# A change to a kernel

A Trainium2 kernel in raw Bass. Each change is traced through the code before it is run; then its result is given, and at the end why.

## The inputs

From the reference program:

~~~python
D_MODEL = 1024
BATCH = 1
SEQ = 512
DEPTH = 2
N_GROUPS = 4
GROUP_WIDTH = D_MODEL // N_GROUPS
D_MIX = N_GROUPS * GROUP_WIDTH
HEAD_DIM = 64
N_HEADS_G = GROUP_WIDTH // HEAD_DIM
RWKV_LORA = 32
RWKV_DECAY_SCALE = math.exp(-0.5)
RWKV_LNX_EPS = 64e-5
RWKV_IN = 3 * GROUP_WIDTH + 2 * RWKV_LORA
RWKV_COLS = RWKV_IN + GROUP_WIDTH
BRANCH_COLS = 4 * GROUP_WIDTH
W_IN_COLS = RWKV_COLS + 3 * BRANCH_COLS
CONV_WIDTH = 3
MOBA_BLOCK = 256
MOBA_TOPK = 3
MOBA_QBLOCK = 128
RET_CHUNK = 128
REL_BUCKETS = 32
REL_MAX_DIST = 128
NORM_EPS = 1e-6
kernel_name = "hymba_style_rwkv7_conv_moba_retnet_hybrid"
_drawn_inputs = setup_inputs
def setup_inputs(seed: int = 0) -> dict:
    key = jax.random.key(seed)
    ks = jax.random.split(key, 17)
    f32 = jnp.float32
    nrm = lambda k, shape: jax.random.normal(k, shape, f32)
    G, L = GROUP_WIDTH, RWKV_LORA
    return {
        "x": nrm(ks[0], (BATCH, SEQ, D_MODEL)),
        "norm_w": 1.0 + 0.02 * nrm(ks[1], (DEPTH, D_MODEL)),
        "w_in": nrm(ks[2], (DEPTH, D_MODEL, W_IN_COLS)) * D_MODEL ** -0.5,
        "w_out": nrm(ks[3], (DEPTH, D_MIX, D_MODEL)) * D_MIX ** -0.5,
        "rwkv_mu": jax.random.uniform(ks[4], (DEPTH, RWKV_IN), f32),
        "rwkv_w0": 0.5 * nrm(ks[5], (DEPTH, G)),
        "rwkv_w2": nrm(ks[6], (DEPTH, L, G)) * 0.5 * L ** -0.5,
        "rwkv_a0": 0.5 * nrm(ks[7], (DEPTH, G)),
        "rwkv_a2": nrm(ks[8], (DEPTH, L, G)) * 0.5 * L ** -0.5,
        "rwkv_k_k": 0.85 + 0.05 * nrm(ks[9], (DEPTH, G)),
        "rwkv_k_a": 1.0 + 0.05 * nrm(ks[10], (DEPTH, G)),
        "rwkv_r_k": 0.1 * nrm(ks[11], (DEPTH, N_HEADS_G, HEAD_DIM)),
        "rwkv_lnx_w": 1.0 + 0.02 * nrm(ks[12], (DEPTH, G)),
        "rwkv_lnx_b": 0.02 * nrm(ks[13], (DEPTH, G)),
        "conv_w": nrm(ks[14], (DEPTH, CONV_WIDTH, G)) * CONV_WIDTH ** -0.5,
        "rel_bias": 0.5 * nrm(ks[15], (REL_BUCKETS, N_HEADS_G)),
        "final_norm_w": 1.0 + 0.02 * nrm(ks[16], (D_MODEL,)),
    }
def setup_inputs(seed=0):
    import zlib
    import numpy as np
    out = dict(_drawn_inputs(seed))
    spreads = {}
    factors = {'rwkv_k_k': 8.0,
     'rwkv_lnx_w': 6.953,
     'rwkv_lnx_b': 6.882,
     'final_norm_w': 8.165,
     'rel_bias': 3.522}
    for name, (base, spread) in spreads.items():
        noise = np.random.default_rng([zlib.crc32(name.encode()), seed]).standard_normal(out[name].shape)
        drawn = base * np.exp(spread * noise) if base else spread * noise
        out[name] = __import__('jax').numpy.asarray(drawn.astype(out[name].dtype))
    for name, factor in factors.items():
        out[name] = (out[name] * factor).astype(out[name].dtype)
    return out
~~~

## The kernel

This version passes the check below. Parts that the changes do not touch are left out, as marked.

~~~python
import math
from contextlib import ExitStack
import numpy as np
import concourse.bass as bass
from concourse import mybir
F32 = mybir.dt.float32
F32R = mybir.dt.float32r
I32 = mybir.dt.int32
U8 = mybir.dt.uint8
ALU = mybir.AluOpType
ACT = mybir.ActivationFunctionType
AX_X = mybir.AxisListType.X
P = 128
DEPTH = 2
T = 512
D = 1024
G = 256
HEADS = 4
N = 64
NT = T // P
KT = D // P
CH = 64
# ... lines 23 to 25 left out
BUCKETS = 32
DECAY = math.exp(-0.5)
NORM_EPS = 1e-6
LNX_EPS = 64e-5
MASKED = -1e30
LEVELS = [1, 2, 4, 8, 16, 32]
RAW, HI, LO = 3, 3, 2
DIST = T + P
# ... lines 34 to 40 left out
TILES = ["k0", "k1", "wa", "r0", "r1", "v0", "v1", "rwkv_g0", "rwkv_g1",
         "rq0", "rq1", "rk0", "rk1", "rv0", "rv1", "ret_g0", "ret_g1",
         "mq0", "mq1", "mk0", "mk1", "mv0", "mv1", "moba_g0", "moba_g1",
# ... lines 44 to 56 stand in the diff
    COL[_n] = (_at, _at + _w)
    _at += _w
N_CONST = _at
# ... lines 60 to 69 left out
    for kind, job in [("copy", j) for j in ("mq0", "mq1", "mk0", "mk1", "mv0", "mv1")] + [(("gate", "moba", 0), 0), (("gate", "moba", 1), 0)] \
# ... lines 71 to 85 left out
    after = {1: [("chunk_g",)], 2: [("chunk_h",)], 3: [("chunk_q",), ("chain", 1)], 4: [("chunk_y1",), ("chain", 2)], 5: [("chain", 3)],
             6: [("chain", 4)], 7: [("chain", 5)], 8: [("chain", 6)], 9: [("chunk_y",)], 10: [("ln_mean",)], 11: [("ln_square",)],
             12: [("ln_var",)], 13: [("ln_recip", 0)], 14: [("ln_recip", 1)], 15: [("ln_scale",)], 16: [("rwkv_finish",)], 17: []}
# ... lines 89 to 98 left out
def project_name(step):
    kind = step[0]
    if kind == "gate":
        return f"{step[1]}_g{step[2]}"
    if kind in ("conv_c", "conv_h", "conv_b"):
        return {"conv_c": "cc", "conv_h": "ch", "conv_b": "cb"}[kind] + str(step[1])
    return step[1]
# ... lines 106 to 113 stand in the diff
        if name not in projections:
            layer.append((name, len(projections) % 2, readers))
            projections.append(name)
    turn = [0]
    def any6(name, readers=1, banks=(2, 3, 4, 5, 6, 7)):
        layer.append((name, banks[turn[0] % len(banks)], readers))
# ... lines 120 to 126 stand in the diff
        elif kind == "shift":
            proj(step[1], 2)
        elif kind == "copy":
# ... lines 130 to 192 left out
        elif kind == "ret_stat":
            layer += [("ret_ms0", 2, 1), ("ret_ms1", 3, 1)]
        elif kind == "project_out":
# ... lines 196 to 206 stand in the diff
    for part, names in (("pro", pro), ("layer", per_layer), ("epi", epi)):
# ... lines 208 to 224 left out
    with ExitStack() as ctx:
# ... lines 226 to 228 left out
        XY = sb("x_or_y", [P, KT, T])
        act_hi = sb("act_hi", [P, KT, T], F32R)
        act_lo = sb("act_lo", [P, KT, T], F32R)
# ... lines 232 to 234 left out
        PG = 1040
        pages = sb("pages", [P, 25 * PG])
        cst = sb("constants", [P, N_CONST])
        lmask = sb("level_mask", [P, 2, len(LEVELS), CH], U8)
        bias = sb("bias", [P, HEADS, T])
        par = sb("params", [P, DEPTH, N_PAR])
        der = sb("params_derived", [P, DEPTH, N_DER])
        lora_w = sb("lora_w", [2 * LORA, DEPTH, G])
        small = sb("small", [P, 32])
        w_end = sb("chunk_decay", [P, 2, NCH])
        def page(i, n=1):
            return pages[:, i * PG:(i + n - 1) * PG + 1024]
        def pair(i):
            return page(i).rearrange("p (a t) -> p a t", a=2)
        def half(i, j):
            return pages[:, i * PG + 512 * j:i * PG + 512 * (j + 1)]
        def const(name):
            a, b = COL[name]
            return cst[:, a:b]
        ident, head_mean, all_mean = const("ident"), const("head_mean"), const("all_mean")
        R, K, V, TH, TA, KN, PI = (pair(i) for i in (0, 1, 2, 3, 4, 5, 7))
        Pd = pages[:, 6 * PG:7 * PG].rearrange("p (a c t) -> p a c t", a=2, c=NCH)
        AR = pages[:, 8 * PG:8 * PG + 2048].rearrange("p (x a t) -> p x a t", x=2, a=2)
        WA = page(10)[:, 0:T]
        KF = pair(24)
        RRAW, MVRAW = pair(24), pair(10)
        BA = pages[:, 11 * PG:11 * PG + 2048].rearrange("p (m x i) -> p m x i", m=MATS, x=2)
        rows = {n: page(i).rearrange("p (t c) -> p t c", t=NT)
                for n, i in (("bet", 13), ("kap", 14), ("v", 15), ("mv", 2), ("rv", 23))}
        SC = pages[:, 16 * PG:16 * PG + MATS * 320].rearrange("p (m c) -> p m c", m=MATS)
        MQ, MK = pair(4), pair(7)
# ... lines 266 to 271 stand in the diff
        Y1 = pair(24)
        CU = pages[:, 23 * PG:24 * PG].rearrange("p (a t) -> p a t", a=2)
# ... lines 274 to 276 left out
        def s(name):
            if name not in sem:
                sem[name] = ctx.enter_context(nc.semaphore(name))
            return sem[name]
# ... lines 281 to 290 left out
        def at(name, layer, n=None):
            return s(name), layer * SIGNALS[name] + (SIGNALS[name] if n is None else n)
        def full(job, layer):
            b, nf, _, _ = locate(job, layer)
            return bank_full[b], nf + 1
        def read(job, layer, n=None):
            b, _, nr, readers = locate(job, layer)
            return bank_read[b], nr + (readers if n is None else n)
        def ps(job, layer):
            return bank[locate(job, layer)[0]]
        def done(job, layer):
            return bank_read[locate(job, layer)[0]]
        def unit(u):
            h, blk = divmod(u, NT)
            return h, h // 2, slice(64 * (h % 2), 64 * (h % 2) + 64), blk
        block = ctx.enter_context(nc.Block())
        @block.sync
# ... lines 308 to 316 stand in the diff
                if i >= RAW:
                    sp.wait_ge(s("w_split"), i - RAW + 1)
                if j < len(TILES):
                    c = TILE_COLS[TILES[j]]
                    src = w_in[layer, :, c:c + P]
# ... lines 322 to 358 stand in the diff
                    j = i - layer * n_stream
                    if j == len(TILES) + 4:
                        for k, m in enumerate(Y_ORDER):
# ... lines 362 to 367 stand in the diff
                    for k in range(RAW):
                        load_weights(i)
                        i += 1
                    for m in range(KT):
# ... lines 372 to 388 stand in the diff
                    pool.wait_ge(*full(STREAM[before[1]], before[0]))
                for a in range(2):
                    k = slice(a * H, (a + 1) * H)
                    raw = w_raw[:, i % RAW, k, :]
                    pool.tensor_tensor(w_hi[:, i % HI, k, :], raw, const("one").unsqueeze(2).to_broadcast([P, H, P]), ALU.mult).then_inc(s("w_high"), 1)
# ... lines 394 to 402 left out
        def _(pe):
            mm = pe.matmul
            def begin(job, layer):
                b, nf, nr, _ = locate(job, layer)
                if nr > 0:
                    pe.wait_ge(bank_read[b], nr)
                return bank[b]
# ... lines 410 to 443 stand in the diff
                    i = layer * len(STREAM) + STREAM.index(job)
# ... lines 445 to 449 left out
                    if job in ("k0", "out0"):
                        pe.wait_ge(*at("y_split" if is_out else "h_split", layer, n + 1))
# ... lines 452 to 458 left out
                def first_half(job):
                    begun.add(job)
                    for n in range(KT // 2):
                        product(job, n)
# ... lines 463 to 468 stand in the diff
                        product("k1", n)
                def shift(job):
                    if job not in ("k0", "k1"):
                        project(job)
                def copy(job):
                    project(job)
                def gate(group, p):
                    project(f"{group}_g{p}")
                def conv_c(p):
                    project(f"cc{p}")
                def conv_h(p):
                    project(f"ch{p}")
# ... lines 481 to 486 stand in the diff
                        end(mm(b[:, :], head_mean, KN[:, p, :], start=True, stop=True), f"kk{p}", layer)
                def lora():
                    pe.wait_ge(*at("lora_in", layer))
# ... lines 490 to 493 left out
                def bonus():
                    for p in range(2):
                        pe.wait_ge(*at("rkv", layer, p + 1))
                        b = begin(f"bonus{p}", layer)
                        end(mm(b[:, :], head_mean, R[:, p, :], start=True, stop=True), f"bonus{p}", layer)
                def to_rows(what):
                    src = {"v": V, "kap": PI, "bet": TA, "alp": AR[:, 0], "mv": MVRAW, "rv": MVRAW}[what]
                    for p in range(2):
# ... lines 502 to 505 left out
                        else:
                            pe.wait_ge(*at({"kap": "kappa", "bet": "beta", "alp": "alpha"}[what], layer))
# ... lines 508 to 694 left out
                def ln_var():
                    for p in range(2):
                        pe.wait_ge(*at("ln_sq", layer, p + 1))
                        b = begin(f"var{p}", layer)
                        end(mm(b[:, :], head_mean, LNS[:, p, :], start=True, stop=True), f"var{p}", layer)
                def ret_stat():
                    for p in range(2):
                        pe.wait_ge(*at("ret_sq", layer, p + 1))
                        b = begin(f"ret_ms{p}", layer)
# ... lines 704 to 714 stand in the diff
                           chain=chain, chunk_y=chunk_y, retain=retain,
                           ln_mean=ln_mean, ln_var=ln_var, ret_stat=ret_stat, project_out=project_out)
# ... lines 717 to 767 stand in the diff
                def shift(job):
                    act.wait_ge(*full(job, layer))
                    dst = {"k": K, "r": R, "v": V}[job[0]][:, int(job[1]), :] if job != "wa" else WA
# ... lines 771 to 776 stand in the diff
                    for p in range(2):
                        act.wait_ge(*read(f"k{p}", layer))
                        go(KN[:, p, :], K[:, p, :], ACT.Square, scale=par[:, layer, KKP + p:KKP + p + 1]).then_inc(s("kk_sq"), 1)
                def kk_norm():
                    for p in range(2):
                        act.wait_ge(*full(f"kk{p}", layer))
                        go(KN[:, p, :], ps(f"kk{p}", layer)[:, :], ACT.Sqrt, scale=64.0).then_inc(done(f"kk{p}", layer), 1)
                def lora_tanh():
                    act.wait_ge(*read("wa", layer))
                    go(WA[0:LORA], WA[0:LORA], ACT.Tanh).then_inc(s("lora_in"), 1)
# ... lines 787 to 792 left out
                def decay_exp():
                    for p in range(2):
                        act.wait_ge(*at("decay_sum", layer, p + 1))
                        src = TH[:, p, :].rearrange("p (c t) -> p c t", t=CH)
                        go(Pd[:, p, :, 1:CH + 1], src, ACT.Exp, scale=-0.5 * DECAY).then_inc(s("decay_exp"), 1)
                        go(PI[:, p, :], TH[:, p, :], ACT.Exp, scale=0.5 * DECAY).then_inc(s("decay_exp"), 1)
                def gate(group, p):
# ... lines 800 to 804 left out
                def copy(job):
                    act.wait_ge(*full(job, layer))
                    p = int(job[2])
                    if job == "rq0":
                        act.wait_ge(*at("kappa", layer))
                    if job[:2] == "rk":
                        act.wait_ge(*at("rotated", layer, 1 + p))
# ... lines 812 to 818 left out
                    go(dst, ps(job, layer)[:, :], ACT.Copy).then_inc(done(job, layer), 1)
                def to_rows(what):
                    for p in range(2):
                        job = f"rows_{what}{p}"
                        act.wait_ge(*full(job, layer))
                        src = ps(job, layer)[:, :]
# ... lines 825 to 829 left out
                        else:
                            if what == "rv" and p == 0 and layer == 0:
                                act.wait_ge(s("bias_out"), 16)
                            if what == "mv":
# ... lines 834 to 839 stand in the diff
                        ins = go(TiT[:, 8 * m:8 * m + 8, :], const("eye64").unsqueeze(1).to_broadcast([P, 8, CH]), ACT.Copy)
# ... lines 841 to 848 left out
                def attend(g):
                    if 1 <= g <= 16:
                        w = ((g - 1) % NT + 1) * P
                        act.wait_ge(*full(f"pt{g - 1}", layer))
                        go(PT[:, g % 2, 0:w], ps(f"pt{g - 1}", layer)[:, 0:w], ACT.Copy).then_inc(done(f"pt{g - 1}", layer), 1)
                    if g <= 15:
                        pb = PB[:, g % 2, 0:(g % NT + 1) * P]
                        act.wait_ge(*at("logit_max", layer, g + 1))
                        go(pb, pb, ACT.Exp, bias=small[:, g % 2:g % 2 + 1], accum_out=small[:, 2 + g % 2:3 + g % 2]).then_inc(s("prob"), 1)
                def conv_c(p):
# ... lines 859 to 861 left out
                    go(CU[:, p, 2:T + 2], ps(f"cc{p}", layer)[:, :], ACT.Copy).then_inc(done(f"cc{p}", layer), 1)
# ... lines 863 to 886 left out
                            go(RSB[:, u % 2, P:w], ps(f"rs{u}", layer)[:, P:w], ACT.Copy, scale=const("k_decay")[:, u:u + 1])\
# ... lines 888 to 899 left out
                        go(LNS[:, p, :], ps(f"var{p}", layer)[:, :], ACT.Sqrt, bias=const("eps")[:, 1:2]).then_inc(done(f"var{p}", layer), 1)
                def ret_root():
                    for p in range(2):
                        act.wait_ge(*read(f"ret_ms{p}", layer))
                        go(RSQ[:, p, :], RSQ[:, p, :], ACT.Sqrt).then_inc(s("ret_root"), 1)
                def split_y(k):
# ... lines 906 to 909 left out
                    else:
                        act.wait_ge(*at({0: "y_rwkv", 1: "y_conv", 3: "y_ret"}[k // 2], layer, k % 2 + 1))
                    go(act_hi[:, k, :], XY[:, k, :], ACT.Copy).then_inc(s("y_hi"), 1)
                def project_out(m):
                    square_x(layer, m)
                run = dict(norm=norm, shift=shift, kk_square=kk_square, kk_norm=kk_norm, lora_tanh=lora_tanh, lora=lora,
# ... lines 916 to 923 left out
        def _(dve):
            tt, ts, stt = dve.tensor_tensor, dve.tensor_scalar, dve.scalar_tensor_tensor
            n_step = [0]
            def mark(ins):
                n_step[0] += 1
                ins.then_inc(s("dve_step"), 1)
# ... lines 930 to 970 stand in the diff
                def shift(job):
# ... lines 972 to 978 left out
                def kk_norm():
# ... lines 980 to 983 left out
                    for p in range(2):
                        stt(KN[:, p, :], K[:, p, :], par[:, layer, KKP + p:KKP + p + 1], KN[:, p, :], ALU.mult, ALU.mult).then_inc(s("kk_unit"), 1)
                def decay_scan():
# ... lines 987 to 989 left out
                    for p in range(2):
                        dve.tensor_tensor_scan(TH[:, p, :], const("chunk_reset"), TH[:, p, :], 0.0, ALU.mult, ALU.add).then_inc(s("decay_sum"), 1)
# ... lines 992 to 1019 left out
                def gate(group, p):
# ... lines 1021 to 1029 left out
                            tt(SC[:, t * HEADS + 2 * p + hh, :], ps(job, layer)[:, 0:320], const("score_mask"), ALU.mult).then_inc(done(job, layer), 1)
# ... lines 1031 to 1034 left out
                    link(dve.tensor_copy(Ti, const("eye64").unsqueeze(1).to_broadcast([P, MATS, CH])))
# ... lines 1036 to 1082 left out
                def conv_c(p):
# ... lines 1084 to 1086 left out
                def conv_h(p):
# ... lines 1088 to 1110 left out
                            ins = tt(par8(GT, c)[:, p], chunk_ps(f"g{c}")[:, p], const("eye64").unsqueeze(1).to_broadcast([P, NT, N]), ALU.add)
# ... lines 1112 to 1144 left out
                        stt(RSB[:, u % 2, 0:P], ps(f"rs{u}", layer)[:, 0:P], const("k_decay")[:, u:u + 1], const("causal"), ALU.mult, ALU.mult)\
# ... lines 1146 to 1177 left out
                def split_y(k):
                    dve.wait_ge(*at("y_hi", layer, Y_ORDER.index(k) + 1))
                    tt(act_lo[:, k, :], XY[:, k, :], act_hi[:, k, :].bitcast(F32), ALU.subtract).then_inc(s("y_split"), 1)
                def project_out(m):
# ... lines 1182 to 1187 stand in the diff
                           conv_out=conv_out, chunk_g=chunk_g, chunk_h=chunk_h, chunk_q=chunk_q, chain=chain, chunk_y=chunk_y,
                           retain=retain, ln_mean=ln_mean, ret_stat=ret_stat, ret_recip=ret_recip, ret_finish=ret_finish,
                           ln_recip=ln_recip, ln_scale=ln_scale, rwkv_finish=rwkv_finish, split_y=split_y,
                           project_out=project_out, decay_exp=pads)
                for name, *args in STEPS:
                    if name in run:
                        run[name](*args)
def shape_constants():
    c = {}
# ... lines 1197 to 1203 stand in the diff
    rot[i[0::2], i[1::2]] = 1.0
    c["rot"] = rot
    c["causal"] = i[:, None] <= i[None, :]
    a, b = np.arange(P)[:, None] % CH, np.arange(CH)[None, :]
    c["score_mask"] = np.concatenate([a < b, a <= b, a < b, a <= b, b < a], axis=1)
    c["eye64"] = a == b
    gamma = 1.0 - 2.0 ** (-5.0 - np.arange(HEADS))
    pos = np.arange(T)
    c["k_decay"] = np.stack([gamma[h] ** -(kb * P + i.astype(np.float64)) * N ** -0.5 for h in range(HEADS) for kb in range(NT)], axis=1)
    c["eps"] = np.tile([[NORM_EPS, LNX_EPS]], (P, 1))
    c["chunk_reset"] = np.tile(pos % CH != 0, (P, 1))
    theta = (1.0 / (10000.0 ** np.linspace(0.0, 1.0, N // 2, dtype=np.float32))).astype(np.float32)
    angle = (pos.astype(np.float32)[None, :] * theta[:, None]).astype(np.float32).astype(np.float64)
    angle = angle[(i % N) // 2]
    c["cos"], c["sin"] = np.cos(angle), np.sin(angle)
    c["ret_eps"] = np.concatenate([NORM_EPS * gamma[2 * p + i[:, None] // N] ** (-2.0 * pos[None, :]) for p in range(2)], axis=1)
    consts = np.concatenate([np.asarray(c[n], np.float32) for n, _ in CONSTS], axis=1)
# ... lines 1221 to 1236 stand in the diff
    import numpy as _np
# ... lines 1238 to 1241 left out
    def give(name, a):
        a = _np.ascontiguousarray(a)
        arrays[f"in_{name}_dram"] = a
# ... lines 1245 to 1251 stand in the diff
    args.append(nc.dram_tensor("out_0_dram", (1, T, D), F32, kind="ExternalOutput").ap())
# ... lines 1253 to 1255 left out
~~~

## The check

Each version is built for the chip and then run in the instruction-level simulator with its race detector on. The run must end, and the outputs must be finite and agree with the reference within bounds. A version can fail by a data race, a semaphore race, a deadlock, NaN or inf, wrong values, a read of memory that it has not written, or a refusal by the build. The simulator fills memory that was never written with NaN and refuses most reads of bytes that still belong to an earlier tile.

## Change 1, to the kernel above

~~~diff
--- before.py
+++ after.py
@@ -44,13 +44,13 @@
          "cc0", "cc1", "ch0", "ch1", "cb0", "cb1", "conv_g0", "conv_g1"]
 OUT_TILES = [f"out{m}" for m in range(KT)]
 STREAM = TILES + OUT_TILES
-MU, W0, A0, KKP, KAP, RKP, LNW, LNB, CONVW, NORMW, FNORM = 0, 7, 9, 11, 13, 15, 17, 19, 21, 27, 35
-N_PAR = 43
+MU, W0, A0, KKP, KAP, RKP, LNW, LNB, CONVW, NORMW = 0, 7, 9, 11, 13, 15, 17, 19, 21, 27
+N_ROWS, N_PAR = 27, 35
 MU_ROW = {"r0": 0, "r1": 1, "k0": 2, "k1": 3, "v0": 4, "v1": 5, "wa": 6}
 MUC, HW0, HA0, KA2, KA1 = 0, 7, 9, 11, 13
 N_DER = 15
-CONSTS = [("ident", 128), ("head_mean", 128), ("all_mean", 128), ("one", 1), ("rot", 128), ("causal", 128),
-          ("score_mask", 320), ("eye64", 64), ("k_decay", 16), ("eps", 2),
+CONSTS = [("ident", 128), ("eps", 2), ("one", 1), ("head_mean", 128), ("all_mean", 1), ("rot", 128), ("causal", 128),
+          ("score_mask", 320), ("eye64", 64), ("k_decay", 16),
           ("chunk_reset", 512), ("cos", 512), ("sin", 512), ("ret_eps", 1024)]
 COL, _at = {}, 0
 for _n, _w in CONSTS:
@@ -106,8 +106,7 @@
 Y_ORDER = [6, 7, 4, 5, 0, 1, 2, 3]
 STEPS = layer_steps()
 def bank_jobs():
-    pro = [("params0", 6, 1), ("params1", 7, 1), *((f"bias_row{h}{j}", 4 + j, 1) for h in range(HEADS) for j in range(2))]
-    pro += [(f"x_in{m}", (3, 4, 5, 6, 7)[m % 5], 1) for m in range(KT)] + [("stat", 2, 1)]
+    pro = [("norm_cols", 7, 1)] + [(f"x_in{m}", m, 1) for m in range(KT)] + [("params0", 3, 1), ("params1", 4, 1)]
     layer = []
     projections = []
     def proj(name, readers):
@@ -120,7 +119,9 @@
         turn[0] += 1
     for step in STEPS:
         kind = step[0]
-        if kind == "k_pair":
+        if kind == "norm":
+            layer.append(("rn", 2, 1))
+        elif kind == "k_pair":
             proj("k0", 2), proj("k1", 2)
         elif kind == "first_half":
             proj(step[1], 2 if "_g" in step[1] else 1)
@@ -196,11 +197,11 @@
             proj(f"out{step[1]}", 1)
             if step[1] == KT - 1:
                 layer.append(("stat", 2, 1))
-    epi = [(f"row{t}{half}", 3 + (2 * t + half) % 5, 1) for t in range(NT) for half in range(2)]
+    epi = [(f"row{m}", 3 + m % 5, 1) for m in range(KT)]
     return pro, layer, epi
 def trunk_kernel(nc, x, norm_w, w_in, w_out, rwkv_mu, rwkv_w0, rwkv_w2, rwkv_a0, rwkv_a2, rwkv_k_k,
                  rwkv_k_a, rwkv_r_k, rwkv_lnx_w, rwkv_lnx_b, conv_w, rel_bias, final_norm_w,
-                 consts, level_masks, bucket_onehot, x_scratch, bias_scratch, out):
+                 consts, level_masks, x_scratch, bias_scratch, out):
     pro, per_layer, epi = bank_jobs()
     place = {}
     full_count, read_count = [0] * 8, [0] * 8
@@ -266,6 +267,13 @@
         Ti, TiT, Xm = (page(i).rearrange("p (m c) -> p m c", m=MATS) for i in (3, 5, 6))
         RQ, RK = pair(21), pair(22)
         bias_rows = pages[:, 21 * PG:21 * PG + HEADS * DIST].rearrange("p (h c) -> p h c", h=HEADS)
+        bias_table = pages[:, 21 * PG + HEADS * DIST:21 * PG + HEADS * DIST + BUCKETS * HEADS].rearrange("p (b h) -> p b h", h=HEADS)
+        out_rows = pages[:, 17 * PG:(17 + NT) * PG].rearrange("p (t c) -> p t c", c=PG)
+        norm_rows = page(10)[0:DEPTH * KT, 0:P]
+        par_rows = page(24)[0:N_ROWS, 0:DEPTH * P].rearrange("r (l c) -> r l c", l=DEPTH)
+        mask_words = page(11)[:, 0:2 * len(LEVELS) * CH].bitcast(I32)
+        fnorm = page(2)
+        mean_sq, root, rms = small[:, 8:12], small[:, 12:16], small[:, 16:20]
         UW = pages[:, 21 * PG:21 * PG + 2048].rearrange("p (m x i) -> p m x i", m=MATS, x=2)
         GT, HP, ST = (page(i).rearrange("p (a c i) -> p a c i", a=2, c=NCH) for i in (5, 3, 6))
         RSB, PB, PT = pair(1), pair(1), pair(10)
@@ -308,9 +316,9 @@
         def _(sp):
             def load(dst, src, name):
                 sp.dma_start(dst, src).then_inc(s(name), 16)
-            load(cst[:, 0:COL["rot"][0]], consts[:, 0:COL["rot"][0]], "const_a")
-            for t in range(NT):
-                load(page(17 + t), x[0, t * P:(t + 1) * P, :], f"x_loaded{t}")
+            a0, a1 = COL["ident"][0], COL["one"][1]
+            load(cst[:, a0:a1], consts[:, a0:a1], "const_a")
+            load(norm_rows, norm_w.rearrange("l (k c) -> (l k) c", c=P), "norm_loaded")
             n_stream = len(STREAM)
             def load_weights(i):
                 layer, j = divmod(i, n_stream)
@@ -322,37 +330,38 @@
                 else:
                     src = w_out[layer, :, (j - len(TILES)) * P:(j - len(TILES) + 1) * P]
                 sp.dma_start(w_raw[:, i % RAW, :, :], src.rearrange("(k p) c -> p k c", p=P)).then_inc(s(f"w_loaded{i % RAW}"), 16)
-            prow = page(13)[0:N_PAR, 0:DEPTH * P].rearrange("r (l c) -> r l c", l=DEPTH)
+            def load_x(t):
+                load(page(17 + t), x[0, t * P:(t + 1) * P, :], f"x_loaded{t}")
+            load_x(0)
             load_weights(0)
+            load_x(1)
+            load_weights(1)
+            load_x(2)
+            load_x(3)
             sp.wait_ge(s("par_clear"), 1)
             rws = lambda a, n: a.rearrange("l (r c) -> r l c", c=P)[0:n]
-            load(prow[0:6], rws(rwkv_mu[:, 0:768], 6), "par_loaded")
-            load(prow[6:7, :, 0:64], rwkv_mu[:, 768:832].rearrange("l (r c) -> r l c", r=1), "par_loaded")
+            load(par_rows[0:6], rws(rwkv_mu[:, 0:768], 6), "par_loaded")
+            load(par_rows[6:7, :, 0:64], rwkv_mu[:, 768:832].rearrange("l (r c) -> r l c", r=1), "par_loaded")
             for r0, a in ((W0, rwkv_w0), (A0, rwkv_a0), (KKP, rwkv_k_k), (KAP, rwkv_k_a), (LNW, rwkv_lnx_w), (LNB, rwkv_lnx_b)):
-                load(prow[r0:r0 + 2], rws(a, 2), "par_loaded")
-            load(prow[RKP:RKP + 2], rwkv_r_k.rearrange("l (r h) n -> r l (h n)", r=2), "par_loaded")
-            load(prow[CONVW:CONVW + 6], conv_w.rearrange("l j (p c) -> (j p) l c", p=2), "par_loaded")
-            load(prow[NORMW:NORMW + 8], rws(norm_w, 8), "par_loaded")
-            for l in range(DEPTH):
-                load(prow[FNORM:FNORM + 8, l, :], final_norm_w.rearrange("(r c) -> r c", c=P), "par_loaded")
-            load(page(14)[0:BUCKETS, 0:HEADS], rel_bias, "bias_in")
-            load(page(14)[BUCKETS:BUCKETS + 1, 0:HEADS], bucket_onehot[BUCKETS:BUCKETS + 1, DIST:DIST + HEADS], "bias_in")
-            load(page(15)[0:BUCKETS + 1, 0:DIST], bucket_onehot[:, 0:DIST], "bias_in")
-            load(cst[:, COL["rot"][0]:], consts[:, COL["rot"][0]:], "const_b")
-            load(page(16)[:, 0:2 * len(LEVELS) * CH].bitcast(I32), level_masks, "const_b")
+                load(par_rows[r0:r0 + 2], rws(a, 2), "par_loaded")
+            load(par_rows[RKP:RKP + 2], rwkv_r_k.rearrange("l (r h) n -> r l (h n)", r=2), "par_loaded")
+            load(par_rows[CONVW:CONVW + 6], conv_w.rearrange("l j (p c) -> (j p) l c", p=2), "par_loaded")
+            load_weights(2)
+            load(bias_table, rel_bias.partition_broadcast(P), "bias_in")
+            load(cst[:, a1:], consts[:, a1:], "const_b")
+            load(mask_words, level_masks, "const_b")
             load(lora_w[0:LORA], rwkv_w2.rearrange("l k c -> k l c"), "const_b")
             load(lora_w[LORA:2 * LORA], rwkv_a2.rearrange("l k c -> k l c"), "const_b")
-            for i in range(1, RAW):
-                load_weights(i)
-            for j in range(2):
-                sp.wait_ge(*read(f"bias_row{HEADS - 1}{j}", -1))
-            load(bias_scratch.rearrange("h q c -> q h c")[:, :, 0:DIST], bias_rows, "bias_out")
-            sp.wait_ge(s("bias_out"), 16)
-            skewed = bias_scratch.rearrange("h q c -> h (q c)")[:, 0:P * DIST].rearrange("h (q c) -> q h c", c=DIST)
-            load(bias[:, :, :], skewed[:, :, P - 1:P - 1 + T], "bias_back")
-            for m in range(KT):
-                sp.wait_ge(*read(f"x_in{m}", -1))
-                load(x_scratch[m], XY[:, m, :], "x_spill")
+            def spill_first_x():
+                for m in range(KT):
+                    sp.wait_ge(*read(f"x_in{m}", -1))
+                    load(x_scratch[m], XY[:, m, :], "x_spill")
+            def skew_bias():
+                sp.wait_ge(s("bias_rows"), 1)
+                load(bias_scratch.rearrange("h q c -> q h c")[:, :, 0:DIST], bias_rows, "bias_out")
+                sp.wait_ge(s("bias_out"), 16)
+                skewed = bias_scratch.rearrange("h q c -> h (q c)")[:, 0:P * DIST].rearrange("h (q c) -> q h c", c=DIST)
+                load(bias[:, :, :], skewed[:, :, P - 1:P - 1 + T], "bias_back")
             i = RAW
             for layer in range(DEPTH):
                 while i < (layer + 1) * n_stream:
@@ -362,6 +371,13 @@
                             sp.wait_ge(*at("y_split", layer, k + 1))
                             sp.wait_ge(s("x_spill"), 16 * KT * (layer + 1))
                             load(XY[:, m, :], x_scratch[m], f"x_back{m}")
+                    if i == 2 * RAW:
+                        spill_first_x()
+                    if i == 3 * RAW:
+                        skew_bias()
+                    if layer == DEPTH - 1 and j == len(TILES):
+                        sp.wait_ge(*full("moba_y1", layer))
+                        load(fnorm, final_norm_w.rearrange("(r d) -> r d", r=1)[0].partition_broadcast(P), "fnorm_loaded")
                     load_weights(i)
                     i += 1
                 if layer < DEPTH - 1:
@@ -372,17 +388,24 @@
                         sp.wait_ge(*read(f"out{m}", layer))
                         load(x_scratch[m], XY[:, m, :], "x_spill")
             for t in range(NT):
-                for hf in range(2):
-                    sp.wait_ge(*read(f"row{t}{hf}", DEPTH))
+                sp.wait_ge(s(f"scaled{t}"), 1)
                 sp.dma_start(out[0, t * P:(t + 1) * P, :], page(17 + t)).then_inc(s("stored"), 16)
             sp.wait_ge(s("stored"), 16 * NT)
         @block.gpsimd
         def _(pool):
-            pool.memset(page(13)[0:N_PAR, 0:DEPTH * P], 0.0).then_inc(s("par_clear"), 1)
+            pool.memset(par_rows, 0.0).then_inc(s("par_clear"), 1)
             H = KT // 2
             pool.wait_ge(s("const_a"), 16)
             n_stream = len(STREAM)
+            def bias_by_distance():
+                pool.memset(bias_rows[:, :, T:DIST], MASKED)
+                pool.wait_ge(s("bias_in"), 16)
+                for bucket, start, stop in bucket_runs():
+                    ins = pool.tensor_copy(bias_rows[:, :, start:stop], bias_table[:, bucket, :].unsqueeze(2).to_broadcast([P, HEADS, stop - start]))
+                ins.then_inc(s("bias_rows"), 1)
             for i in range(DEPTH * n_stream):
+                if i == 3:
+                    bias_by_distance()
                 pool.wait_ge(s(f"w_loaded{i % RAW}"), 16 * (i // RAW + 1))
                 if i >= HI:
                     before = divmod(i - HI, n_stream)
@@ -410,34 +433,32 @@
             def end(ins, job, layer):
                 ins.then_inc(bank_full[locate(job, layer)[0]], 1)
             pe.wait_ge(s("const_a"), 16)
-            pe.wait_ge(s("par_loaded"), 16 * 13)
-            for l in range(DEPTH):
-                b = begin(f"params{l}", -1)
-                end(pe.transpose(b[:, 0:N_PAR], page(13)[0:N_PAR, l * P:(l + 1) * P], ident[0:N_PAR, 0:N_PAR]), f"params{l}", -1)
-            pe.wait_ge(s("bias_in"), 48)
-            for h in range(HEADS):
-                for j in range(2):
-                    b = begin(f"bias_row{h}{j}", -1)
-                    end(mm(b[:, 0:DIST // 2], page(14)[0:BUCKETS + 1, h:h + 1].to_broadcast([BUCKETS + 1, P]),
-                           page(15)[0:BUCKETS + 1, j * (DIST // 2):(j + 1) * (DIST // 2)], start=True, stop=True), f"bias_row{h}{j}", -1)
-            for m in range(KT):
-                b = begin(f"x_in{m}", -1)
+            pe.wait_ge(s("norm_loaded"), 16)
+            b = begin("norm_cols", -1)
+            end(pe.transpose(b[:, 0:DEPTH * KT], norm_rows, ident[0:DEPTH * KT, 0:DEPTH * KT]), "norm_cols", -1)
+            for t in range(NT):
+                pe.wait_ge(s(f"x_loaded{t}"), 16)
+                for m in range(KT):
+                    b = begin(f"x_in{m}", -1) if t == 0 else ps(f"x_in{m}", -1)
+                    ins = pe.transpose(b[:, t * P:(t + 1) * P], page(17 + t)[:, m * P:(m + 1) * P], ident)
+                    if t == NT - 1:
+                        end(ins, f"x_in{m}", -1)
+            def stat(layer, m):
+                b = begin("stat", layer) if m == 0 else ps("stat", layer)
+                pe.wait_ge(s("x_sq"), layer * KT + m + 1)
                 for t in range(NT):
-                    if m == 0:
-                        pe.wait_ge(s(f"x_loaded{t}"), 16)
-                    ins = pe.transpose(b[:, t * P:(t + 1) * P], page(17 + t)[:, m * P:(m + 1) * P], ident)
-                end(ins, f"x_in{m}", -1)
-            def stat(layer, m):
-                if m == 0:
-                    begin("stat", layer)
-                pe.wait_ge(s("x_sq"), (layer + 1) * KT + m + 1)
-                ins = mm(ps("stat", layer)[:, :], all_mean, half(24, m % 2), start=m == 0, stop=m == KT - 1)
+                    ins = mm(b[:, t:t + 1], half(24, m % 2)[:, t * P:(t + 1) * P], const("all_mean"),
+                             start=m == 0 and t == 0, stop=m == KT - 1, skip_group_check=True)
                 if m < KT - 1:
                     ins.then_inc(s("x_sq_used"), 1)
                 else:
                     end(ins, "stat", layer)
-            for m in range(KT):
-                stat(-1, m)
+            def row(m):
+                pe.wait_ge(*read(f"out{m}", DEPTH - 1))
+                b = begin(f"row{m}", DEPTH)
+                for t in range(NT):
+                    ins = pe.transpose(b[:, t * P:(t + 1) * P], XY[:, m, t * P:(t + 1) * P], ident)
+                end(ins, f"row{m}", DEPTH)
             for layer in range(DEPTH):
                 begun = set()
                 def product(job, n):
@@ -463,6 +484,17 @@
                 def project(job):
                     for n in range(KT // 2 if job in begun else 0, KT):
                         product(job, n)
+                def norm():
+                    pe.wait_ge(s("rms"), layer + 1)
+                    b = begin("rn", layer)
+                    for t in range(NT):
+                        ins = mm(b[:, t * P:(t + 1) * P], rms[:, t:t + 1].to_broadcast([P, P]), ident, start=True, stop=True)
+                    end(ins, "rn", layer)
+                    if layer == 0:
+                        pe.wait_ge(s("par_loaded"), 16 * 10)
+                        for l in range(DEPTH):
+                            b = begin(f"params{l}", -1)
+                            end(pe.transpose(b[:, 0:N_ROWS], par_rows[:, l, :], ident[0:N_ROWS, 0:N_ROWS]), f"params{l}", -1)
                 def k_pair():
                     for n in range(KT):
                         product("k0", n)
@@ -481,6 +513,8 @@
                 def conv_b(p):
                     project(f"cb{p}")
                 def kk_square():
+                    if layer == 0:
+                        pe.wait_ge(s("const_b"), 16 * 4)
                     for p in range(2):
                         pe.wait_ge(*at("kk_sq", layer, p + 1))
                         b = begin(f"kk{p}", layer)
@@ -704,11 +738,11 @@
                         end(mm(b[:, :], head_mean, RSQ[:, p, :], start=True, stop=True), f"ret_ms{p}", layer)
                 def project_out(m):
                     project(f"out{m}")
-                    if m > 0:
-                        stat(layer, m - 1)
-                    if m == KT - 1:
-                        stat(layer, m)
-                run = dict(k_pair=k_pair, first_half=first_half, shift=shift, copy=copy, gate=gate, conv_c=conv_c, conv_h=conv_h,
+                    for n in (m - 1, m) if m == KT - 1 else (m - 1,) if m > 0 else ():
+                        if layer == DEPTH - 1:
+                            row(n)
+                        stat(layer, n)
+                run = dict(norm=norm, k_pair=k_pair, first_half=first_half, shift=shift, copy=copy, gate=gate, conv_c=conv_c, conv_h=conv_h,
                            conv_b=conv_b, kk_square=kk_square, lora=lora, bonus=bonus, to_rows=to_rows, scores=scores,
                            inverse_x=inverse_x, inverse_y=inverse_y, rotate=rotate, attend=attend,
                            chunk_b=chunk_b, chunk_uw=chunk_uw, chunk_g=chunk_g, chunk_h=chunk_h, chunk_q=chunk_q, chunk_y1=chunk_y1,
@@ -717,51 +751,37 @@
                 for name, *args in STEPS:
                     if name in run:
                         run[name](*args)
-            for t in range(NT):
-                for hf in range(2):
-                    b = begin(f"row{t}{hf}", DEPTH)
-                    for j in range(4):
-                        m = 4 * hf + j
-                        if t == 0:
-                            pe.wait_ge(*at("h_raw", DEPTH, m + 1))
-                        ins = pe.transpose(b[:, j * P:(j + 1) * P], half(13 + m // 2, m % 2)[:, t * P:(t + 1) * P], ident)
-                    end(ins, f"row{t}{hf}", DEPTH)
         @block.scalar
         def _(act):
             go = act.activation
-            act.wait_ge(s("const_b"), 16 * 4)
-            for l in range(DEPTH):
-                act.wait_ge(*full(f"params{l}", -1))
-                go(par[:, l, :], ps(f"params{l}", -1)[:, 0:N_PAR], ACT.Copy).then_inc(done(f"params{l}", -1), 1)
-            for h in range(HEADS):
-                for j in range(2):
-                    act.wait_ge(*full(f"bias_row{h}{j}", -1))
-                    go(bias_rows[:, h, j * (DIST // 2):(j + 1) * (DIST // 2)], ps(f"bias_row{h}{j}", -1)[:, 0:DIST // 2], ACT.Copy)\
-                        .then_inc(done(f"bias_row{h}{j}", -1), 1)
+            act.wait_ge(s("const_a"), 16)
+            for t in range(NT):
+                act.wait_ge(s(f"x_loaded{t}"), 16)
+                go(page(12), page(17 + t), ACT.Square, scale=D ** -0.5, accum_out=mean_sq[:, t:t + 1]).then_inc(s("x_mean"), 1)
+                act.wait_ge(s("x_mean"), t + 1)
+            go(root, mean_sq, ACT.Sqrt, bias=const("eps")[:, 0:1]).then_inc(s("root"), 1)
+            act.wait_ge(*full("norm_cols", -1))
+            go(par[:, :, NORMW:NORMW + KT], ps("norm_cols", -1)[:, 0:DEPTH * KT].rearrange("p (l k) -> p l k", l=DEPTH), ACT.Copy)\
+                .then_inc(done("norm_cols", -1), 1)
+            for m in range(1, KT, 2):
+                act.wait_ge(*full(f"x_in{m}", -1))
+                go(XY[:, m, :], ps(f"x_in{m}", -1)[:, :], ACT.Copy).then_inc(done(f"x_in{m}", -1), 1)
             def square_x(layer, m):
-                if layer < 0:
-                    act.wait_ge(*read(f"x_in{m}", -1))
-                else:
-                    act.wait_ge(*read(f"out{m}", layer))
+                act.wait_ge(*read(f"out{m}", layer))
                 if m >= 2:
-                    act.wait_ge(s("x_sq_used"), (layer + 1) * (KT - 1) + m - 1)
-                elif layer >= 0:
+                    act.wait_ge(s("x_sq_used"), layer * (KT - 1) + m - 1)
+                go(half(24, m % 2), XY[:, m, :], ACT.Square).then_inc(s("x_sq"), 1)
+            for layer in range(DEPTH + 1):
+                if layer > 0:
                     act.wait_ge(*full("stat", layer - 1))
-                go(half(24, m % 2), XY[:, m, :], ACT.Square).then_inc(s("x_sq"), 1)
-            for m in range(KT):
-                square_x(-1, m)
-            for layer in range(DEPTH + 1):
-                def root_of_mean():
-                    act.wait_ge(*full("stat", layer - 1))
-                    go(half(0, 0), ps("stat", layer - 1)[:, :], ACT.Sqrt, bias=const("eps")[:, 0:1]).then_inc(done("stat", layer - 1), 1)
+                    go(root, ps("stat", layer - 1)[:, 0:NT], ACT.Sqrt, bias=const("eps")[:, 0:1]).then_inc(done("stat", layer - 1), 1)
                 if layer == DEPTH:
-                    root_of_mean()
-                    for t in range(NT):
-                        act.wait_ge(*full(f"row{t}0", DEPTH))
-                        go(page(17 + t)[:, 0:T], ps(f"row{t}0", DEPTH)[:, :], ACT.Copy).then_inc(done(f"row{t}0", DEPTH), 1)
+                    act.wait_ge(s("rms"), DEPTH + 1)
+                    act.wait_ge(*read(f"row{KT - 1}", DEPTH))
+                    for t in (1, 3):
+                        go(page(17 + t), page(17 + t), ACT.Copy, scale=rms[:, t:t + 1]).then_inc(s(f"scaled{t}"), 1)
                     break
                 def norm():
-                    root_of_mean()
                     for k in range(KT):
                         act.wait_ge(*at("h_raw", layer, k + 1))
                         go(act_hi[:, k, :], half(13 + k // 2, k % 2), ACT.Copy).then_inc(s("h_hi"), 1)
@@ -771,6 +791,10 @@
                     n = 64 if job == "wa" else P
                     c = MUC + MU_ROW[job]
                     if job == "k0":
+                        if layer == 0:
+                            for l in range(DEPTH):
+                                act.wait_ge(*full(f"params{l}", -1))
+                                go(par[:, l, 0:N_ROWS], ps(f"params{l}", -1)[:, 0:N_ROWS], ACT.Copy).then_inc(done(f"params{l}", -1), 1)
                         act.wait_ge(s("derived"), 5)
                     go(dst[0:n], ps(job, layer)[0:n, :], ACT.Identity, scale=der[0:n, layer, c:c + 1]).then_inc(done(job, layer), 1)
                 def kk_square():
@@ -834,6 +858,8 @@
                                 act.wait_ge(*read(f"bonus{p}", layer))
                             go(rows[what][:, :, p * P:(p + 1) * P], src.rearrange("p (t c) -> p t c", t=NT), ACT.Copy).then_inc(done(job, layer), 1)
                 def inverse_start():
+                    if layer == 0:
+                        act.wait_ge(s("const_b"), 16 * 4)
                     act.wait_ge(*full("scores311", layer))
                     act.wait_ge(*at("rho", layer))
                     for m in range(2):
@@ -930,41 +956,58 @@
                 return n_step[0]
             def link(ins):
                 dve.wait_ge(s("dve_step"), mark(ins))
-            dve.wait_ge(s("const_b"), 16 * 4)
-            link(dve.tensor_copy(lmask[:].rearrange("p a l c -> p (a l c)"), page(16)[:, 0:2 * len(LEVELS) * CH].bitcast(I32)))
-            for l in range(DEPTH):
-                dve.wait_ge(*read(f"params{l}", -1))
-            for c, n, src, a, b in ((MUC, 7, MU, -1.0, 1.0), (HW0, 2, W0, 0.5, 0.0), (HA0, 2, A0, 0.5, 0.0),
-                                    (KA2, 2, KAP, 0.5, 0.0), (KA1, 2, KAP, -0.5, 1.0)):
-                ts(der[:, :, c:c + n], par[:, :, src:src + n], a, b, ALU.mult, ALU.add).then_inc(s("derived"), 1)
-            dve.wait_ge(s("derived"), 5)
-            for m in range(KT):
+            def reciprocal_of_root(layer):
+                if layer > 0:
+                    dve.wait_ge(*read("stat", layer - 1))
+                else:
+                    dve.wait_ge(s("root"), 1)
+                dve.reciprocal(rms, root).then_inc(s("rms"), 1)
+            reciprocal_of_root(0)
+            for m in range(0, KT, 2):
                 dve.wait_ge(*full(f"x_in{m}", -1))
                 dve.tensor_copy(XY[:, m, :], ps(f"x_in{m}", -1)[:, :]).then_inc(done(f"x_in{m}", -1), 1)
+            dve.wait_ge(*read("norm_cols", -1))
+            def evacuate_row(m):
+                if m == 0:
+                    dve.wait_ge(s("fnorm_loaded"), 16)
+                dve.wait_ge(*full(f"row{m}", DEPTH))
+                tt(out_rows[:, :, m * P:(m + 1) * P], ps(f"row{m}", DEPTH)[:, :].rearrange("p (t c) -> p t c", t=NT),
+                   fnorm[:, m * P:(m + 1) * P].unsqueeze(1).to_broadcast([P, NT, P]), ALU.mult).then_inc(done(f"row{m}", DEPTH), 1)
             for layer in range(DEPTH + 1):
-                def scaled(k, weight_col):
-                    l = min(layer, DEPTH - 1)
-                    stt(half(13 + k // 2, k % 2), XY[:, k, :], par[:, l, weight_col + k:weight_col + k + 1], half(0, 0), ALU.mult, ALU.mult)\
+                def scaled(k):
+                    stt(half(13 + k // 2, k % 2), XY[:, k, :], par[:, layer, NORMW + k:NORMW + k + 1], ps("rn", layer)[:, :], ALU.mult, ALU.mult)\
                         .then_inc(s("h_raw"), 1)
                 def low(k):
                     dve.wait_ge(*at("h_hi", layer, k + 1))
-                    tt(act_lo[:, k, :], half(13 + k // 2, k % 2), act_hi[:, k, :].bitcast(F32), ALU.subtract).then_inc(s("h_split"), 1)
+                    ins = tt(act_lo[:, k, :], half(13 + k // 2, k % 2), act_hi[:, k, :].bitcast(F32), ALU.subtract)
+                    ins.then_inc(s("h_split"), 1)
                 def norm():
-                    dve.wait_ge(*read("stat", layer - 1))
-                    link(dve.reciprocal(half(0, 0), half(0, 0)))
+                    dve.wait_ge(*full("rn", layer))
                     for k in range(KT):
-                        scaled(k, NORMW)
+                        if layer == 0 and k % 2:
+                            dve.wait_ge(*read(f"x_in{k}", -1))
+                        scaled(k)
                         if k >= 1:
                             low(k - 1)
                     low(KT - 1)
+                    if layer == 0:
+                        derive()
+                def derive():
+                    for l in range(DEPTH):
+                        dve.wait_ge(*read(f"params{l}", -1))
+                    for c, n, src, a, b in ((MUC, 7, MU, -1.0, 1.0), (HW0, 2, W0, 0.5, 0.0), (HA0, 2, A0, 0.5, 0.0),
+                                            (KA2, 2, KAP, 0.5, 0.0), (KA1, 2, KAP, -0.5, 1.0)):
+                        ts(der[:, :, c:c + n], par[:, :, src:src + n], a, b, ALU.mult, ALU.add).then_inc(s("derived"), 1)
+                    dve.wait_ge(s("derived"), 5)
+                    dve.wait_ge(s("const_b"), 16 * 4)
+                    link(dve.tensor_copy(lmask[:].rearrange("p a l c -> p (a l c)"), mask_words))
+                if layer > 0:
+                    reciprocal_of_root(layer)
                 if layer == DEPTH:
-                    dve.wait_ge(*read("stat", layer - 1))
-                    link(dve.reciprocal(half(0, 0), half(0, 0)))
-                    for k in range(KT):
-                        scaled(k, FNORM)
-                    for t in range(NT):
-                        dve.wait_ge(*full(f"row{t}1", DEPTH))
-                        dve.tensor_copy(page(17 + t)[:, T:2 * T], ps(f"row{t}1", DEPTH)[:, :]).then_inc(done(f"row{t}1", DEPTH), 1)
+                    dve.wait_ge(*read(f"row{KT - 1}", DEPTH))
+                    dve.wait_ge(s("rms"), DEPTH + 1)
+                    for t in (0, 2):
+                        ts(page(17 + t), page(17 + t), rms[:, t:t + 1], None, ALU.mult).then_inc(s(f"scaled{t}"), 1)
                     break
                 def pads():
                     dve.memset(Pd[:, :, :, 0:1], 1.0).then_inc(s("pads"), 1)
@@ -1182,6 +1225,9 @@
                     dve.wait_ge(*full(f"out{m}", layer))
                     dve.wait_ge(s(f"x_back{m}"), 16 * (layer + 1))
                     tt(XY[:, m, :], XY[:, m, :], ps(f"out{m}", layer)[:, :], ALU.add).then_inc(done(f"out{m}", layer), 1)
+                    if layer == DEPTH - 1:
+                        for n in (m - 1, m) if m == KT - 1 else (m - 1,) if m > 0 else ():
+                            evacuate_row(n)
                 run = dict(norm=norm, shift=shift, kk_norm=kk_norm, decay_scan=decay_scan, factors=factors, bonus=bonus,
                            gate=gate, scores=scores, inverse_start=inverse_start, inverse_y=inverse_y, rotate=rotate,
                            attend=attend, attend_out=attend_out, conv_c=conv_c, conv_h=conv_h, conv_b=conv_b,
@@ -1197,7 +1243,7 @@
     i = np.arange(P)
     c["ident"] = np.eye(P)
     c["head_mean"] = (i[:, None] // N == i[None, :] // N) / N
-    c["all_mean"] = np.full((P, P), 1.0 / D)
+    c["all_mean"] = np.full((P, 1), 1.0 / D)
     c["one"] = np.ones((P, 1))
     rot = np.zeros((P, P))
     rot[i[1::2], i[0::2]] = -1.0
@@ -1221,16 +1267,15 @@
     levels = np.stack([(a // (2 * n) == b // (2 * n)) & (a // n % 2 == 1) & (b // n % 2 == 0) for n in LEVELS], axis=1)
     levels_t = np.stack([(a // (2 * n) == b // (2 * n)) & (a // n % 2 == 0) & (b // n % 2 == 1) for n in LEVELS], axis=1)
     level_masks = np.stack([levels, levels_t], axis=1).reshape(P, -1).astype(np.int32)
-    dist = T - 1 - np.arange(DIST)
+    return consts, level_masks
+def bucket_runs():
+    dist = T - 1 - np.arange(T)
     exact = BUCKETS // 2
     d_f = np.maximum(dist, 1).astype(np.float32)
     large = exact + (np.log(d_f / exact) / math.log(P / exact) * (BUCKETS - exact)).astype(np.int32)
     bucket = np.where(dist < exact, dist, np.minimum(large, BUCKETS - 1))
-    bucket = np.where(dist < 0, BUCKETS, bucket)
-    onehot = np.zeros((BUCKETS + 1, DIST + HEADS), np.float32)
-    onehot[bucket, np.arange(DIST)] = 1.0
-    onehot[BUCKETS, DIST:] = MASKED
-    return consts, level_masks, onehot
+    starts = [0] + [i for i in range(1, T) if bucket[i] != bucket[i - 1]] + [T]
+    return [(int(bucket[a]), a, b) for a, b in zip(starts, starts[1:])]
 _INS = ["x", "norm_w", "w_in", "w_out", "rwkv_mu", "rwkv_w0", "rwkv_w2", "rwkv_a0", "rwkv_a2", "rwkv_k_k",
         "rwkv_k_a", "rwkv_r_k", "rwkv_lnx_w", "rwkv_lnx_b", "conv_w", "rel_bias", "final_norm_w"]
 def kernel(**inputs):
@@ -1245,7 +1290,7 @@
         args.append(nc.dram_tensor(f"in_{name}_dram", a.shape, mybir.dt.from_np(a.dtype), kind="ExternalInput").ap())
     for name in _INS:
         give(name, inputs[name])
-    for name, a in zip(("consts", "level_masks", "bucket_onehot"), shape_constants()):
+    for name, a in zip(("consts", "level_masks"), shape_constants()):
         give(name, a)
     args.append(nc.dram_tensor("x_scratch", (KT, P, T), F32, kind="Internal").ap())
     args.append(nc.dram_tensor("bias_scratch", (HEADS, P, DIST + 1), F32, kind="Internal").ap())
~~~

### Trace

1. The hunks in order.
- Layout: `FNORM` goes, `N_ROWS, N_PAR = 27, 35`, `eps` and `one` move up, and `all_mean` has width 1.
- `bank_jobs`: the prologue becomes `norm_cols` (bank 7), `x_in0..7` (banks 0..7) and `params0/1` (banks 3 and 4). Each layer gains `("rn", 2, 1)`, and the epilogue has eight `row{m}` jobs.
- New views: `bias_table`, `out_rows`, `norm_rows`, `par_rows`, `mask_words`, `fnorm`, and `mean_sq/root/rms` in `small[:, 8:20]`.
- Sync queue: new load order, with the spill at `i == 6`, the bias skew at `i == 9`, the fnorm load, and stores waiting on `scaled{t}`.
- Pool: the memset of `par_rows`, and `bias_by_distance` at `i == 3`.
- PE: new prologue, one-column `stat`, `row`, `norm`, and a `const_b` wait in `kk_square`.
- ACT: row mean squares, `root`, odd `x_in` copies, params copies in `shift("k0")`, and the final scaling.
- DVE: reciprocal, even `x_in` copies, `scaled` reading PSUM `rn`, `derive`, and `evacuate_row`.
- Host: `bucket_runs` replaces the one-hot table.

2. Constants. The first load covers 128 + 2 + 1 = 131 columns on `const_a`. Pool uses `one`, ACT uses `eps` and PE uses `ident`, and each waits for `const_a` 16. The rest comes with four `const_b` DMAs, 64 in all. PE waits 64 before `head_mean`, DVE waits in `derive`, and ACT waits before `eye64`. The counts agree.

3. Parameters. `par_loaded` receives 2 + 6 + 1 + 1 = 10 DMAs, and PE waits for 160. `norm_cols` transposes 16 rows to columns l*8+k, and ACT writes them to par columns 27..34 of 35. Params fill 0..26. `derive` waits for both params reads, and ACT copies them in `shift("k0")` after its own `norm`. Could that be a cycle? ACT's `norm` needs only `h_raw`, which DVE gives before `derive`, and `k0` products need `h_split`, not `derive`. It closes.

4. Bias. `bias_rows` takes 4*640 = 2560 elements from page 21 and `bias_table` the next 128, ending at 2688. Page 24 starts at 3120, so `par_rows` is clear of both. Does the increment on the last Pool copy cover the earlier ones? The Trainium skill's GPSIMD page says an instruction completes when all eight cores are done, and its TensorE page gives each Q7 a strict FIFO, so it does. The SP queue waits for `bias_rows` 1 at i=9, and inside `bias_by_distance` Pool waits only for `bias_in`. No cycle appears.

5. Prologue banks. PE at t=0, m=7 waits for the bank 7 read of `norm_cols`. ACT makes that read after all four `x_loaded{t}`. The SP queue issues those before any `w_split` wait, so this advances. Bank 2 holds `x_in2`, read by DVE once with `done("x_in2", -1)`, which brings `bank_read[2]` to 1.

6. Layer norm. ACT sums Square(x/32) over 1024 columns, and the square root adds eps. DVE inverts to `rms` and PE waits for `rms` 1. The product of broadcast `rms[:, t]` with `ident` gives rms[n] in every row, in columns t*128 onward of bank 2. Each write is a complete `start=True` product in disjoint columns, so clearing bits of the bank loses no data.

7. Who releases bank 2 after `rn`? The job is `layer.append(("rn", 2, 1))`, which declares one reader. `begin` waits `pe.wait_ge(bank_read[b], nr)`, where `locate` gives the reads due from earlier jobs of that bank. `read` adds `readers` to the same `nr`, so the declared reader counts.
- Fill: `end(ins, "rn", layer)` raises `bank_full[2]`.
- DVE waits `full("rn", layer)`, then eight `scaled(k)` read `ps("rn", layer)`. Each carries only `.then_inc(s("h_raw"), 1)`.
- `low(k)` sets `ins = tt(...)` and carries only `ins.then_inc(s("h_split"), 1)`.
- `derive` raises `derived` and `dve_step`; ACT's `norm` raises `h_hi`.

8. Could the increment stand elsewhere? The unchanged omitted lines belong to the kernel before the change, which has no job named `rn`, and no changed line contains `done("rn", ...)`. For k=0, 3 and 7 the increments are h_raw 1, 4 and 8 and h_split up to 8; `bank_read[2]` stays at 1 throughout. Could some other instruction's `done` on bank 2 stand in? Such an instruction first waits for `full` of a later bank 2 job, which PE has to begin first.

9. The next bank 2 job. `any6` rotates through banks 2..7 starting at 2, and later jobs such as `ret_ms0` and `stat` also name bank 2. The first of these in layer 0 has earlier reads `x_in2` (1) plus `rn` (1), so `begin` waits for `bank_read[2] >= 2` while it stands at 1. PE is in order and stops there. If the first job were as late as `stat` of layer 0, the wait would still be unmet. ACT and DVE then wait for that job's `bank_full`, Pool waits for PE to use weights, and the SP queue waits for `w_split`. Nothing outside this ring raises the count.

10. Remaining places. `fnorm` (page 2) waits for `moba_y1` of the last layer, and the 33 TILES are already loaded by then, so it adds no cycle. In `stat`, `start` is true only at m=0, t=0. Columns 1..3 find their bits clear and overwrite, and later m add, which suits four columns in one bank. `row(n)` waits for the `out{n}` read, and DVE multiplies into pages 17..20. `scaled{t}` follows the `row7` read, where the DVE order makes all earlier rows complete. The memset of `par_rows` precedes its loads through `par_clear`. No other fault shows here.

11. Weighing. The missing read signal for `rn` is met on every schedule, early in layer 0 at the first later job in bank 2, before any output is stored. The DVE reads of `rn` themselves are ordered after `bank_full`, and no writer follows because PE never proceeds, so no race precedes the stall. The forecast is a hang, with PE waiting for a second count on `bank_read[2]`.

Verdict before the run: it deadlocks (chance of passing: 4 in 100).

### Result

The version deadlocked.

~~~text
DeadlockException: Deadlock detected!
simulate(): machine quiescent with 22 timeline(s) still parked — deadlock:
  core 0 I-104: parked on SemWait { wait: SyncWait { sync_type: semaphore, id: 129, ant_name: Some("w_split"), wait_mode: sem_ge_imm, wait_value: Some(6), wait_reg: None }, receive_overhead_ns: 0 }
  core 0 I-1243: parked on SemWait { wait: SyncWait { sync_type: semaphore, id: 110, ant_name: Some("bank2_read"), wait_mode: sem_ge_imm, wait_value: Some(2), wait_reg: None }, receive_overhead_ns: 29 }
  core 0 I-413: parked on SemWait { wait: SyncWait { sync_type: semaphore, id: 101, ant_name: Some("bank1_full"), wait_mode: sem_ge_imm, wait_value: Some(3), wait_reg: None }, receive_overhead_ns: 8 }
  core 0 I-6185: parked on SemWait { wait: SyncWait { sync_type: semaphore, id: 101, ant_name: Some("bank1_full"), wait_mode: sem_ge_imm, wait_value: Some(3), wait_reg: None }, receive_overhead_ns: 8 }
[cut]
~~~

## Trying a fix

Steps 7 to 9 found it: I-1243 parks on bank2_read for 2, the reads of x_in2 and rn, and only x_in2's ever arrives. The bank1_full 3 and w_split 6 waits stand behind that stall. The repair here is to release rn once, after all eight scaled reads.

~~~diff
--- before.py
+++ after.py
@@ -982,4 +982,6 @@
                     ins = tt(act_lo[:, k, :], half(13 + k // 2, k % 2), act_hi[:, k, :].bitcast(F32), ALU.subtract)
                     ins.then_inc(s("h_split"), 1)
+                    if k == KT - 1:
+                        ins.then_inc(done("rn", layer), 1)
                 def norm():
                     dve.wait_ge(*full("rn", layer))
~~~

low(KT - 1) waits for the eighth h_hi, which follows the eighth h_raw, so all scaled reads are complete before its new increment. Bank 2 then gets one count per rn, in each of the two layers. The risks are that one instruction may not accept two increments, and that the spill after layer 0, the bias skew or the last output stage, never fully run, hides a second fault. Both weigh little against the direct match. Chance of passing: 88 in 100.

The patched version was refused by the build.

~~~text
AssertionError: I-6894: 2 semaphore updates (h_split, bank2_read) on one instruction; bass accepts 1. The compiler would reject bank2_read. Put bank2_read on a later instruction.
  line 949, in trunk_kernel: @block.vector
  line 1242, in _: run[name](*args)
  line 994, in norm: low(KT - 1)
  line 985, in low: ins.then_inc(done("rn", layer), 1)
~~~

### A second try, on top of the first

The build refused the first patch before any simulation, so that patch fell short while its cause stands untested. It gave the last low two updates: I-6894 carries h_split and bank2_read, and bass accepts one on this instruction. The traceback names norm, low(KT - 1) and the added ins.then_inc(done("rn", layer), 1). Neither existing signal can be swapped with the waits as they stand. PE needs h_split 8 for the last products, and ACT needs h_raw 8 before it makes the eighth act_hi. The release therefore needs an instruction of its own in this repair, after the eight scaled reads. A four-column copy out of rn behind low(KT - 1) is a real last read of the bank. Its target mean_sq was last read by ACT's first root, which precedes rms 1 and hence rn, and no printed line reads it later.

~~~diff
--- before.py
+++ after.py
@@ -982,6 +982,4 @@
                     ins = tt(act_lo[:, k, :], half(13 + k // 2, k % 2), act_hi[:, k, :].bitcast(F32), ALU.subtract)
                     ins.then_inc(s("h_split"), 1)
-                    if k == KT - 1:
-                        ins.then_inc(done("rn", layer), 1)
                 def norm():
                     dve.wait_ge(*full("rn", layer))
@@ -993,4 +991,5 @@
                             low(k - 1)
                     low(KT - 1)
+                    dve.tensor_copy(mean_sq, ps("rn", layer)[:, 0:NT]).then_inc(done("rn", layer), 1)
                     if layer == 0:
                         derive()
~~~

Each instruction now has one update, and bank2_read rises once per rn after low(KT - 1) has seen h_hi 8, so every scaled read is complete. The second layer's copy into mean_sq follows the first through PE's wait before the next rn. Remaining risks are a left-out use of small columns 8 to 11, which is unlikely since the change claims them, and a fault in the spill, bias skew or final scaling that the stall hid. Chance of passing: 88 in 100.

The patched version passed the check.

The patch cures the stall: the code now gives one `bank2_read` count per `rn`, and the simulator run ends with no further fault that the check reports, though the patched version was not run on a chip. The first forecast's "Both weigh little" was wrong, as the build took one update on that instruction. The second try's "The release therefore needs an instruction of its own" is too wide. With `("rn", 2, 0)`, PE's wait for `h_split` 8 in the `k0` products would order later writes to bank 2 after the `scaled` reads, provided that `k0` comes before the next job in that bank; the step order is left out. The copy's data serve nothing; it costs a DVE instruction, and bank 2 stays booked past the last `scaled` read. That left-out lines leave `small` columns 8 to 11 alone was a guess.

## Why change 1 failed

A booked reader is a debt: `begin` makes PE wait for every read booked earlier on that bank, so the reads themselves, or instructions ordered after them, must pay it. That rule comes from `pe.wait_ge(bank_read[b], nr)` and the third field of the job. Before the change the root of the mean went through SBUF, in `half(0, 0)`, and ACT released `stat` with `done("stat", layer - 1)`; DVE read no PSUM bank in `norm`. A chip would hang too: the Trainium skill's page on debugging hangs names unsatisfiable semaphore waits as a cause.

The trace in hindsight. The trace's forecast was right, and steps 7 to 9 decided it. Step 9 has one likely false clause: "ACT and DVE then wait for that job's `bank_full`". The message prints two waits on `bank1_full`, a later projection in bank 1, and no engine names. The same step's "the SP queue waits for `w_split`" fits the load loop at `i` = 8, since 8 - 3 + 1 = 6. `locate` is left out, so step 7's reading of `nr` rested on its use in `begin` and `read`; the message supports it. The passing run of the patched version settles, for the simulator, the doubts that steps 3, 4, 5, 6 and 10 closed.

To carry over. When a change adds a job to a table that books expected reads per PSUM bank, check that its readers issue exactly that many increments. If each reader's one update is already taken, look for the semaphore that orders the last read, here `h_split` or `h_hi`, before placing or dropping a signal.
